# A change to a kernel

A Trainium2 kernel in Tile. Each change is traced through the code before it is run; then its result is given, and at the end why.

## The inputs

From the reference program:

~~~python
D_MODEL = 1024
BATCH = 1
SEQ = 1024
DEPTH = 2
DEC_BATCH = 8
DEC_SEQ = 1
PAST_LEN = 1024
PAGE_SIZE = 128
N_A_LAYERS = DEPTH // 2
N_B_LAYERS = DEPTH - N_A_LAYERS
MIX_WIDTH = D_MODEL
XATTN_HEADS = 4
XATTN_WIDTH = MIX_WIDTH // 4
XATTN_HEAD_DIM = XATTN_WIDTH // XATTN_HEADS
N_MEM = 256
HGRN_WIDTH = MIX_WIDTH - XATTN_WIDTH
HGRN_HEAD_DIM = 128
HGRN_HEADS = HGRN_WIDTH // HGRN_HEAD_DIM
HGRN_CHUNK = 64
SWA_HEAD_DIM = 64
SWA_WIDTH = MIX_WIDTH - XATTN_WIDTH
SWA_HEADS = SWA_WIDTH // SWA_HEAD_DIM
SWA_KV_HEADS = 4
SWA_GROUP = SWA_HEADS // SWA_KV_HEADS
SWA_KV_WIDTH = SWA_KV_HEADS * SWA_HEAD_DIM
WINDOW = 128
ROPE_THETA = 10000.0
D_FF = 4 * D_MODEL
EPS = 1e-6
kernel_name = 'yoco_hgrn2_swa_sink_memxattn_step'
_drawn_inputs = setup_inputs
def setup_inputs(seed: int = 0) -> dict:
    key = jax.random.key(seed)
    ks = iter(jax.random.split(key, 32))
    def nrm(shape, scale):
        return jax.random.normal(next(ks), shape, jnp.float32) * scale
    def gain(shape):
        return 1.0 + 0.05 * jax.random.normal(next(ks), shape, jnp.float32)
    mem_shape_c = (DEPTH, DEC_BATCH, N_MEM, XATTN_HEADS, XATTN_HEAD_DIM)
    swa_shape_c = (DEC_BATCH, WINDOW, SWA_KV_HEADS, SWA_HEAD_DIM)
    return {
        'x_prompt': nrm((BATCH, SEQ, D_MODEL), 1.0),
        'x_sample': nrm((DEC_BATCH, DEC_SEQ, D_MODEL), 1.0),
        'cache_mem_k': nrm(mem_shape_c, 1.0),
        'cache_mem_v': nrm(mem_shape_c, 1.0),
        'state_hgrn': nrm((N_A_LAYERS, DEC_BATCH, HGRN_HEADS, HGRN_HEAD_DIM, HGRN_HEAD_DIM), 0.5),
        'state_swa_k': nrm(swa_shape_c, 1.0),
        'state_swa_v': nrm(swa_shape_c, 1.0),
        'mem_prompt': nrm((BATCH, N_MEM, D_MODEL), 1.0),
        'mem_norm': gain((DEPTH, D_MODEL)),
        'w_mem_kv': nrm((DEPTH, D_MODEL, 2 * XATTN_WIDTH), D_MODEL ** -0.5),
        'w_in_a': nrm((N_A_LAYERS, D_MODEL, 4 * HGRN_WIDTH + XATTN_WIDTH), D_MODEL ** -0.5),
        'lb_logits': nrm((N_A_LAYERS, HGRN_WIDTH), 1.0),
        'hgrn_norm': gain((N_A_LAYERS, HGRN_WIDTH)),
        'w_in_b': nrm((N_B_LAYERS, D_MODEL, SWA_WIDTH + XATTN_WIDTH), D_MODEL ** -0.5),
        'sinks': nrm((N_B_LAYERS, SWA_HEADS), 0.5),
        'kv_norm': gain((D_MODEL,)),
        'w_kv': nrm((D_MODEL, 2 * SWA_KV_WIDTH), D_MODEL ** -0.5),
        'w_out': nrm((DEPTH, MIX_WIDTH, D_MODEL), MIX_WIDTH ** -0.5),
        'norm_pre_mix': gain((DEPTH, D_MODEL)),
        'norm_post_mix': gain((DEPTH, D_MODEL)),
        'norm_pre_mlp': gain((DEPTH, D_MODEL)),
        'norm_post_mlp': gain((DEPTH, D_MODEL)),
        'w_up': nrm((DEPTH, D_MODEL, D_FF), D_MODEL ** -0.5),
        'w_down': nrm((DEPTH, D_FF, D_MODEL), D_FF ** -0.5),
    }
def setup_inputs(seed=0):
    import zlib
    import numpy as np
    out = dict(_drawn_inputs(seed))
    spreads = {}
    factors = {'sinks': 8.0}
    for name, (base, spread) in spreads.items():
        noise = np.random.default_rng([zlib.crc32(name.encode()), seed]).standard_normal(out[name].shape)
        drawn = base * np.exp(spread * noise) if base else spread * noise
        out[name] = __import__('jax').numpy.asarray(drawn.astype(out[name].dtype))
    for name, factor in factors.items():
        out[name] = (out[name] * factor).astype(out[name].dtype)
    return out
~~~

## The kernel

This version passes the check below. Parts that the changes do not touch are left out, as marked.

~~~python
from contextlib import ExitStack
import numpy as np
import concourse.bass as bass
import concourse.tile as tile
from concourse import mybir
from concourse._compat import with_exitstack
F32 = mybir.dt.float32
F32R = mybir.dt.float32r
U8 = mybir.dt.uint8
AF = mybir.ActivationFunctionType
ALU = mybir.AluOpType
AX = mybir.AxisListType
P = 128
D = 1024
KT = D // P
NP_ = 1024
NS = 8
N = NP_ + NS
CH = 344
NCH = 3
# ... lines 21 to 26 left out
def trunk_kernel(ctx, tc, xT, memT, wia, wib, wkk, wkv, wmk, wo, wu, wd, cmk, cmv, sth, ssk, ssv,
                 gains, sinkb, sinkc, cosd, sind, identd, lvmd, swmd,
                 yT, mko, mvo, hpo, kpo, vpo, hso, kso, vso):
    nc = tc.nc
    V, A, T, G, S = nc.vector, nc.scalar, nc.tensor, nc.gpsimd, nc.sync
    uid = [0]
    def nm(s):
        uid[0] += 1
        return f"{s}_{uid[0]}"
    cpool = ctx.enter_context(tc.tile_pool(name="cpool", bufs=1))
    wpool = ctx.enter_context(tc.tile_pool(name="wpool", bufs=1))
# ... lines 38 to 40 left out
    BUFS = {"k": 6, "q": 4, "c": 4, "r": 3, "p": 3, "t": 2, "s": 2, "ct": 5, "sm": 12, "s8": 4,
            "mv": 1, "ph": 1, "cqs": 2, "sq8": 1, "msk": 1, "kn": 1, "kn2": 1}
    def slot(tag, shape=(P, N), dt=F32):
        return spool.tile(list(shape), dt, tag=tag, name=nm(tag), bufs=BUFS[tag])
# ... lines 45 to 57 left out
    def f32(ap):
        return ap.bitcast(F32)
    def tt(eng, out, a, b, op):
        return eng.tensor_tensor(out, a, b, op=op)
# ... lines 62 to 67 left out
    def cs(c):
        return slice(c * CH, (c + 1) * CH)
    def weave(*streams):
        todo = []
        for i, st in enumerate(streams):
            fs, a, b = st if isinstance(st, tuple) else (st, 0.0, 1.0)
            todo += [(a + (b - a) * (j + 0.5) / len(fs), i, j, f) for j, f in enumerate(fs)]
        for *_, f in sorted(todo, key=lambda t: t[:3]):
# ... lines 76 to 79 left out
    G.memset(ones, 1.0)
    eps = const([P, 1], "eps")
    G.memset(eps, EPS)
# ... lines 83 to 95 left out
    vsd = dram([NH, NS, P], "vsd")
    vnd = dram([NS, 256], "vnd")
# ... lines 98 to 109 left out
    def rstd_tok(*accs, square=None):
        st = slot("sm", (P, 4))[:RB]
        ps = psum("ax")
        for i in range(4):
            for n, acc in enumerate(accs):
# ... lines 115 to 120 left out
        A.activation(st, src, AF.Sqrt, bias=eps[:RB], scale=1.0 / D)
# ... lines 122 to 133 left out
    def rstd_cols(R, c, eighth, whole=None):
# ... lines 135 to 138 left out
        sl = slice(bl[0], bl[-1] + 1)
        if whole is not None:
            if c == NCH - 1:
# ... lines 142 to 152 left out
    def split(src, hi, lo, lo_eng):
        A.copy(hi, src)
        tt(lo_eng, lo, src, f32(hi), ALU.subtract)
    def split_gain(src, g, hi, lo):
        A.activation(hi, src, AF.Copy, scale=g)
        V.scalar_tensor_tensor(lo, src, g, f32(hi), op0=ALU.mult, op1=ALU.subtract)
    last_load = [None]
    def load_w(src, tags=None, n=None):
        raw = wpool.tile([P, D], F32, tag="wr", name=nm("wr"), bufs=2)
        if n is None:
            last_load[0] = S.dma_start(raw, src)
        else:
            raw = raw[:, :n * 256]
            S.dma_start(raw.rearrange("p (m f) -> p m f", m=n), src)
        if tags is None:
            w = wpool.tile([P, 2, D], F32R, tag="ws", name=nm("ws"), bufs=3)
# ... lines 169 to 173 left out
        split(raw, hi, lo, G)
# ... lines 175 to 179 left out
    def fold_w(i):
        src, base, nk = FOLDED[i]
        raw, hi, lo = slot("t", (P, D)), slot("s", (P, D), F32R), slot("s", (P, D), F32R)
        S.dma_start(raw, src)
        r = raw.rearrange("p (k f) -> p k f", k=nk)
        tt(G, r, r, gn[:, base:base + nk].unsqueeze(2).to_broadcast([P, nk, D // nk]), ALU.mult)
        split(raw, hi, lo, G)
        for j, t in enumerate((hi, lo)):
            S.dma_start(wfd[i, j], f32(t))
    def load_folded(i, tags=None):
        if tags is None:
            w = wpool.tile([P, 2, D], F32R, tag="ws", name=nm("ws"), bufs=3)
            hi, lo = w[:, 0], w[:, 1]
        else:
            hi, lo = (slot(t, (P, D), F32R) for t in tags)
        for j, t in enumerate((hi, lo)):
            S.dma_start(f32(t), wfd[i, j])
        return hi, lo
# ... lines 198 to 201 left out
    def dense_chunk(w, c, evac, ks=range(KT)):
        ps = psum("dn")[:, :CH]
        ks = list(ks)
        for i, k in enumerate(ks):
            mm3(ps, w[0][:, k * P:(k + 1) * P], w[1][:, k * P:(k + 1) * P], X[:, k, 0, cs(c)], X[:, k, 1, cs(c)],
                i == 0, i == len(ks) - 1)
        evac(c, ps)
    def dense(w, evac, **kw):
        for c in range(NCH):
            dense_chunk(w, c, evac, **kw)
    def mem_load():
        mt = [slot("s", (P, 4, 256)) for _ in range(2)]
# ... lines 214 to 216 left out
    def mem_norm(mt):
        sq = [slot("t", (P, 4, 256)) for _ in range(2)]
# ... lines 219 to 227 left out
    def mem_kv(l, mt, r, out):
        box = {"ps": [psum("ac") for _ in range(2)]}
        def part(kk):
            if kk % 2 == 0:
                box["x"] = xm = [slot("p", (P, 4, 256), F32R) for _ in range(2)]
                for k in range(4):
# ... lines 234 to 236 left out
                    split(t, xm[0][:, k], xm[1][:, k], G)
# ... lines 238 to 243 left out
        def last():
            kvt = slot("s" if l else "k", (P, 2, 512))
            for t in range(2):
                A.copy(kvt[:, t], box["ps"][t])
            S.dma_start(mko[l].rearrange("t p f -> p t f"), kvt[:, :, :256])
            S.dma_start(mvo[l].rearrange("t p f -> p t f"), kvt[:, :, 256:])
            k2 = [slot("k", (P, 4, 256), F32R) for _ in range(2)]
            for p in range(2):
# ... lines 252 to 254 left out
                for e in range(2):
                    src = ps[e * 64:e * 64 + 64, :256]
                    for d in range(2):
                        A.copy(k2[0][d * 64:d * 64 + 64, 2 * p + e], src)
                    for d in range(2):
                        tt(V, k2[1][d * 64:d * 64 + 64, 2 * p + e], src,
                           f32(k2[0][e * 64:e * 64 + 64, 2 * p + e]), ALU.subtract)
            if l == 0:
                mv = slot("mv", (P, 2, 256))
                V.tensor_copy(mv, kvt[:, :, 256:])
                out.extend([k2, mv])
# ... lines 266 to 270 left out
    def cq_pair(w, p, cqs, R):
        qs = [slot("q", (P, NP_), F32R) for _ in range(2)]
        def evac(c, ps):
            lim = CH if c < 2 else NP_ - 2 * CH
            dst = slice(c * CH, c * CH + lim)
            for e in range(2):
                q = qs[e]
                hi, lo = slice(e * 64, e * 64 + 64), slice(64 - e * 64, 128 - e * 64)
                A.copy(q[hi, dst], ps[hi, :lim])
                tt(V, q[lo, dst], ps[hi, :lim], f32(q[hi, dst]), ALU.subtract)
            if c == 2:
                tt(V, cqs[:, p], ps[:, lim:], R[:, -NS:], ALU.mult)
        return qs, w, evac
    class Group:
        def __init__(self, e, box, s1, vsrc, dst, first=False):
# ... lines 286 to 291 left out
        def s2(self):
            self.PT = slot("t", (P, 2, 512))
            for kb in range(2):
# ... lines 295 to 298 left out
                (A.copy if kb else V.tensor_copy)(self.PT[:, kb, js[0] * P:], ps[:, js[0] * P:])
# ... lines 300 to 313 left out
        def s4(self):
# ... lines 315 to 320 left out
            A.copy(o[:, 1], ps)
            S.dma_start(self.dst, o[:, 1])
    def group_steps(gs):
        n = len(gs)
        def step(i):
# ... lines 326 to 329 left out
            yield
# ... lines 331 to 335 left out
        for i in range(-1, n + 2):
            g = step(i)
            out += [lambda g=g: next(g, None)] * 2
        return out
    def run_groups(gs, fill):
        for i, f in enumerate(group_steps(gs)):
            f()
            if i % 2 == 0:
                for f in fill.get(i // 2 - 1, ()):
                    f()
    def mem_groups(p, qs, k2, mv, r8):
        gs = []
        for hf in range(2):
            box = {}
            for e in range(2):
                h = 2 * p + e
                def s1(Pm, den, hf=hf, e=e, h=h):
                    mx = slot("sm", (P, 4))
                    for qq in range(2):
                        ps = psum("ax")
                        for u in range(2):
                            i = hf * 4 + qq * 2 + u
                            o = ps[:, u * 256:(u + 1) * 256]
                            ql = qs[e][:, i * P:(i + 1) * P]
# ... lines 360 to 369 left out
                gs.append(Group(e, box, s1, lambda j, kb, h=h: mv[:, kb, h * 64:h * 64 + 64],
                                mixs[6 + p][:, hf * 512:(hf + 1) * 512]))
        return gs
    def mem_sample(l, cqs, qtag, ktag):
        box = {}
# ... lines 375 to 377 left out
        def start():
            qz = box["q"] = slot(qtag, (P, 576))
            G.memset(qz, 0.0)
            qv = qz[:, :544].rearrange("p (b r) -> p b r", r=68)
            for p in range(2):
                for e in range(2):
                    ro = slice(e * 64, e * 64 + 64)
                    V.tensor_copy(qv[ro, :, p * 34 + e], cqs[ro, p])
# ... lines 386 to 394 left out
        def softmax():
# ... lines 396 to 403 left out
            pz = [chunk_tile(288) for _ in range(2)]
            ps = psum("ax")
            for kb in range(2):
                G.memset(pz[kb], 0.0)
# ... lines 408 to 421 left out
        def out():
# ... lines 423 to 425 left out
            for p in range(2):
                T.transpose(ps[:, p * 32:(p + 1) * 32], avs[:, p * P:(p + 1) * P], ident[:32, :32])
                so = slot("s8", (P, NS))
                for e in range(2):
                    ro = slice(e * 64, e * 64 + 64)
                    V.tensor_copy(so[ro], ps[ro, p * 32:(p + 1) * 32].rearrange("p (b h) -> p h b", h=4)[:, 2 * p + e])
                S.dma_start(mixs[6 + p][:, NP_:], so)
# ... lines 433 to 436 left out
    def lower_bound():
        z = gn[:, G_LB:G_LB + NH]
        e, t = slot("sm", (P, NH)), slot("sm", (P, NH))
        tt(V, e, z, z, ALU.subtract)
# ... lines 441 to 443 left out
        tt(V, lb, e, e, ALU.subtract)
# ... lines 445 to 458 left out
    def proj_f(h, box, R):
        def step(c):
# ... lines 461 to 463 left out
            dense_chunk(w, c, ev)
        return [lambda c=c: step(c) for c in range(NCH)]
# ... lines 466 to 471 left out
    def proj_v(h, box, R):
        def step(c):
# ... lines 474 to 476 left out
            dense_chunk(w, c, ev)
        return [lambda c=c: step(c) for c in range(NCH)]
    def proj_vt(h, box):
        def step(b):
# ... lines 481 to 484 left out
            if b == 2:
                vs = chunk_tile(P)[:NS]
                T.transpose(ps[:NS, :P], vT[:, NP_:], ident)
                V.tensor_copy(vs, ps[:NS, :P])
# ... lines 489 to 493 left out
            A.copy(box["vt"][:, 4 * b:4 * b + 4].rearrange("p c v -> p (c v)"), ps)
        return [lambda b=b: step(b) for b in range(3)]
    def proj_silu(i, box, name, R):
        def step(c):
# ... lines 498 to 504 left out
            dense_chunk(box[name + "w"], c, ev)
        return [lambda c=c: step(c) for c in range(NCH)]
    def proj_smp(h, box, smp):
        def step():
            for i, n in enumerate("fkqg"):
                V.tensor_copy(smp[:, h, i], box[n][:, NP_:])
        return [step]
    def hgrn_head(h, lvm, box, put):
        st = {}
        def tree():
            Tw = st["Tw"] = slot("r")
            Tm = st["T"] = [box["f"][:, :NP_]]
            off = 0
            for lv in range(7):
                n = NP_ >> (lv + 1)
# ... lines 520 to 522 left out
                Tm.append(d)
# ... lines 524 to 531 left out
        def gather(lv):
            m = 1 << lv
            e = early_keys(lv).rearrange("p (a b s t) -> p a b s t", a=4, s=2, t=m)
            for d in range(2):
                A.copy(e[:, :, :, d], blocks(box["k"][:, :NP_], m, 64 // m)[:, :, d, :, d])
        def diag(hf):
# ... lines 538 to 545 left out
            sl = slice(hf * 512, hf * 512 + 512)
            tt(V, q[:, sl], q[:, sl], f[:, sl], ALU.mult)
        def level(lv):
# ... lines 549 to 555 left out
            qv, kv, tv = blocks(q[:, :NP_], m, nb), blocks(k[:, :NP_], m, nb), blocks(st["T"][lv], 1, nb)
            for d in range(2):
# ... lines 558 to 561 left out
                tt(G, o, o, tv[:, :, d, :, late].to_broadcast([P, 4, nb, m]), ALU.mult)
# ... lines 563 to 569 left out
        def keys():
            k = box["k"]
            kt = st["kt"]
            for hf in range(2):
# ... lines 574 to 577 left out
                A.copy(kt[:, 4 * hf:4 * hf + 4].rearrange("p c v -> p (c v)"), ps)
# ... lines 579 to 614 left out
        def gated(hf):
# ... lines 616 to 619 left out
            sl = slice(hf * 512, hf * 512 + 512)
            V.scalar_tensor_tensor(g[:, sl], pt, gain(G_HG, h), g[:, sl], op0=ALU.mult, op1=ALU.mult)
            put(h, sl, g[:, sl])
        return ([tree, lambda: diag(0), lambda: diag(1)] + [lambda lv=lv: level(lv) for lv in range(7)]
                + [keys, lambda: state(0), lambda: state(1), lambda: values(0), lambda: values(1),
                   lambda: gated(0), lambda: gated(1)])
    def hgrn_sample(h, smp, osb):
        box = {}
        def load():
            box["s"], box["v"] = slot("s", (P, NS, P)), slot("s", (P, NS, P))
            load_late(box["s"], sth[:, h].rearrange("b k v -> k b v"))
            S.dma_start(box["v"].rearrange("p b v -> p (b v)"),
                        vsd[h:h + 1].rearrange("o b v -> o (b v)").to_broadcast([P, NS * P]))
        def state():
            ss, vb = box["s"], box["v"]
            tt(V, ss, ss, smp[:, h, 0].unsqueeze(2).to_broadcast([P, NS, P]), ALU.mult)
            tt(G, vb, vb, smp[:, h, 1].unsqueeze(2).to_broadcast([P, NS, P]), ALU.mult)
            tt(V, ss, ss, vb, ALU.add)
            S.dma_start(hso[:, h].rearrange("b k v -> k b v"), ss)
        def out():
            ps = psum("ax")
            for b in range(NS):
                T.matmul(ps[:, b:b + 1], box["s"][:, b], smp[:, h, 2, b:b + 1], start=True, stop=True)
            V.tensor_copy(osb[:, h], ps[:, :NS])
        return [load, state, out]
    def hgrn_sample_out(h0, h1, smp, osb):
        n = (h1 - h0) * NS
# ... lines 647 to 649 left out
        for h in range(h0, h1):
            V.scalar_tensor_tensor(osb[:, h], osb[:, h], gain(G_HG, h), r[:, (h - h0) * NS:(h - h0 + 1) * NS],
# ... lines 652 to 663 left out
    u2 = const([RB, NCH, 4], "u2")
    u4 = const([RB, NCH, 4], "u4")
    def post_norm(Y, c, acc, gpost, hsrc, hdst, nxt, scaled):
        hts, box = [], {}
        def stat():
            for i, n in enumerate((3, 3, 2)):
                ht = slot("s" if i < 2 else "t", (P, 3, CH))
                S.dma_start(ht[:, :n], hsrc[3 * i:3 * i + n, :, cs(c)].rearrange("k p t -> p k t"))
                hts.append(ht)
# ... lines 673 to 678 left out
        def step(k):
            y, h = Y[k][:, cs(c)], hts[k // 3][:, k % 3]
            V.scalar_tensor_tensor(y, y, gain(gpost, k), box["r"], op0=ALU.mult, op1=ALU.mult)
            tt(V if k % 4 == 3 else G, y, y, h, ALU.add)
# ... lines 683 to 686 left out
            if k % 4:
                a = hts[0][:, 0] if k < 4 else hts[1][:, 1]
                tt(V if k < 4 else G, a, a, h, ALU.add)
            hi, lo = X[:, k, 0, cs(c)], X[:, k, 1, cs(c)]
            if scaled:
                split(y, hi, lo, G if k % 4 == 1 else V)
# ... lines 693 to 703 left out
        def next_b():
            if nxt is not None and scaled:
                A.copy(nxt[:, cs(c)], bcast(box["n"]))
        bg.extend([stat, stat_b] + [lambda k=k: step(k) for k in range(KT)] + [stat_next, next_b])
# ... lines 708 to 712 left out
    def out_early(l, box):
        box["Y"] = Y = []
        def load(c):
            ts = []
            for g in (EARLY[:3], EARLY[3:]):
                t = slot("k", (P, 3, CH))
                for i, k in enumerate(g):
                    S.dma_start(t[:, i], mixs[k][:, cs(c)])
                ts.append((g, t))
            for g, t in ts:
                for i, k in enumerate(g):
                    split(t[:, i], X[:, k, 0, cs(c)], X[:, k, 1, cs(c)], G if i == 2 else V)
        def tile(m, c):
            if c == 0:
                Y.append(slot("k"))
                box["w"] = load_w(wo[l, m])
            dense_chunk(box["w"], c, lambda c, ps: A.copy(Y[m][:, cs(c)], ps), ks=EARLY)
        return [lambda c=c: load(c) for c in range(NCH)], [lambda m=m, c=c: tile(m, c) for m in range(ME) for c in range(NCH)]
# ... lines 731 to 733 left out
    def out_late(l, box, ws, hsrc, hdst):
        Y = box["Y"]
        accs = slot("t", (P, NCH, CH))
        Y += [slot(t) for t in ("q", "q", "k", "k")]
        def full(m, c):
            def ev(c, ps):
                A.copy(Y[m][:, cs(c)], ps)
                sumsq(accs[:, c], Y[m][:, cs(c)], m == ME, G if m % 2 else V)
            dense_chunk(ws[1 + m - ME], c, ev, ks=EARLY + LATE)
        def rest(m, c):
            ps = psum("dn")[:, :CH]
            w = ws[0]
            for i, k in enumerate(LATE):
# ... lines 747 to 750 left out
            sumsq(accs[:, c], y, False, V if m % 2 else G)
        for c in range(NCH):
# ... lines 753 to 756 left out
    def out_proj(l, hsrc, hdst, gate):
        ws = [load_w(wo[l, m], tags=None if m < 3 else U_TAGS[m - 3]) for m in range(KT)]
        groups = ((6, 7, 0), (1, 2, 3), (4, 5))
        order = (6, 7, 0, 1, 2, 3, 4, 5)
        for c in range(NCH):
            for g in groups:
                t = slot("k", (P, 3, CH))
                for i, k in enumerate(g):
# ... lines 765 to 767 left out
        accs = slot("t", (P, NCH, CH))
        def ev(m):
            def f(c, ps):
                A.copy(Y[m][:, cs(c)], ps)
                sumsq(accs[:, c], Y[m][:, cs(c)], m == 0, V if m % 2 else G)
            return f
        for c in range(NCH):
            for m in range(KT):
                dense_chunk(ws[m], c, ev(m), ks=order)
                tick()
            post_norm(Y, c, accs[:, c], G_POSTMIX + 8 * l, hsrc, hdst, G_PREMLP + 8 * l, False)
    def mlp(l, hsrc, hdst, nxt, side=()):
# ... lines 780 to 782 left out
        def up_ev(g, j):
            tags = U_TAGS[(4 * g + j) % 5]
            hi, lo = slot(tags[0], (P, N), F32R), slot(tags[1], (P, N), F32R)
            u[g, j] = (hi, lo)
            def ev(c, ps):
                r = chunk_tile()
                A.activation(r, ps, AF.Relu)
                A.activation(hi[:, cs(c)], r, AF.Square)
                tt(G, r, r, r, ALU.mult)
                tt(V, lo[:, cs(c)], r, f32(hi[:, cs(c)]), ALU.subtract)
            return ev
        def up(g, j):
            w = load_w(wu[l, 4 * g + j])
            dense(w, up_ev(g, j))
        def dn_ev(g, m, acc=None):
            def ev(c, ps):
                y = Y[m][:, cs(c)]
                if g == 0:
                    A.copy(y, ps)
                else:
                    tt(V, y, y, ps, ALU.add)
                if acc is not None:
                    sumsq(acc[:, c], y, m == 0, V if m % 2 else G)
            return ev
        def dn_chunk(w, g, m, c, ev):
            ps = psum("dn")[:, :CH]
            for j in range(4):
                o = (m % 2) * 512 + j * P
                hi, lo = u[g, j]
                mm3(ps, w[0][:, o:o + P], w[1][:, o:o + P], hi[:, cs(c)], lo[:, cs(c)], j == 0, j == 3)
            ev(c, ps)
        def dn_pair(g, m2, accs=None):
            w = load_w(wd[l, g, m2])
            for m in (2 * m2, 2 * m2 + 1):
                for c in range(NCH):
                    dn_chunk(w, g, m, c, dn_ev(g, m, accs))
        ws = [load_w(wu[l, j]) for j in range(3)]
        evs = [up_ev(0, j) for j in range(3)]
        for c in range(NCH):
            for j in range(3):
                dense_chunk(ws[j], c, evs[j])
                tick(2)
        up(0, 3)
        side = list(side)
        for g in range(NG - 1):
            up(g + 1, 0)
            for m2 in range(4):
                dn_pair(g, m2)
                if side and m2 % 2:
                    side.pop(0)()
            for j in range(1, 4):
                up(g + 1, j)
        g = NG - 1
        accs = slot("t", (P, NCH, CH))
        ws = [load_w(wd[l, g, m2], tags=None if m2 < 3 else U_TAGS[(4 * NG) % 5]) for m2 in range(4)]
        for c in range(NCH):
            for m in range(KT):
                dn_chunk(ws[m // 2], g, m, c, dn_ev(g, m, accs))
                tick()
            post_norm(Y, c, accs[:, c], G_POSTMLP + 8 * l, hsrc, hdst, nxt, True)
    def swa_values(wv, vt, kvn, c, r1):
        for i in ((0, 1), (2, 3, 4), (5, 6, 7, 8))[c]:
            t0, rows = (i * P, P) if i < 8 else (960, 72)
            ps = psum("dn")
            for k in range(KT):
                w = wv[k // 4]
                o = (k % 4) * 256
                mm3(ps[:rows, :256], X[:, k, 0, t0:t0 + rows], X[:, k, 1, t0:t0 + rows],
                    w[0][:, o:o + 256], w[1][:, o:o + 256], k == 0, k == KT - 1)
            if i < 8:
                A.activation(vt[i // 4][:, i % 4], ps[:, :256], AF.Copy, scale=r1[:, i:i + 1])
            else:
                A.activation(kvn[64:72], ps[64:72, :256], AF.Copy, scale=r1[64:72, 8:9])
            tick()
        if c == NCH - 1:
            S.dma_start(vpo, vt[1][:, 3])
            S.dma_start(vso[:, 127, :], kvn[64:72])
            S.dma_start(vnd, kvn[64:72])
    def raw_tile(w):
        raw = slot("r")
        return raw, w, lambda c, ps: A.copy(raw[:, cs(c)], ps)
    def rope(raw, cosb, sinb):
        rot = slot("r")
# ... lines 866 to 888 stand in the diff
            if c == 0:
# ... lines 890 to 898 stand in the diff
            for hf in range(2):
                sl = slice(hf * 512, hf * 512 + 512)
                for e in range(2):
                    q = qs[e]
# ... lines 903 to 909 stand in the diff
        for hf in range(2):
            box = {}
            for e in range(2):
                hh = 2 * p + e
                kvh = 2 * j + e
                def s1(Pm, den, hf=hf, e=e, hh=hh):
                    kh, kl = ks[e]
                    mx, es = slot("sm", (P, 4)), slot("sm", (P, 4))
                    for qq in range(2):
                        bank = psum("ax")
                        todo = []
                        for jj in (2 * qq, 2 * qq + 1):
                            i = 4 * hf + jj
                            k0, off = (i - 1, 0) if i else (0, P)
                            n = 256 - off
                            ps = bank[:, (jj % 2) * 256:(jj % 2) * 256 + n]
                            ql = qs[e][:, i * P:(i + 1) * P]
                            T.matmul(ps, ql, kh[:, k0 * P:k0 * P + n], start=True, stop=False)
                            T.matmul(ps, ql, kl[:, k0 * P:k0 * P + n], start=False, stop=True)
                            todo.append((jj, off, ps))
                        for jj, off, ps in todo:
                            V.tensor_tensor_reduce(
                                out=Pm[:, jj, off:], in0=ps, in1=swm[:, jj % 2, off:], scale=0.125,
                                scalar=snkb[:, hh:hh + 1], op0=ALU.add, op1=ALU.max, accum_out=mx[:, jj:jj + 1])
                    V.tensor_scalar(mx, mx, -1.0, None, op0=ALU.mult)
                    A.activation(es, mx, AF.Exp, bias=snkb[:, hh:hh + 1])
                    for jj in range(4):
                        off = P if 4 * hf + jj == 0 else 0
                        A.activation(Pm[:, jj, off:], Pm[:, jj, off:], AF.Exp, bias=mx[:, jj:jj + 1],
                                     accum_out=den[:, jj:jj + 1])
                    tt(V, den, den, es, ALU.add)
                def vsrc(jj, kb, hf=hf, kvh=kvh):
                    blk = 4 * hf + jj - 1 + kb
                    return vt[blk // 4][:, blk % 4, kvh * 64:kvh * 64 + 64]
                gs.append(Group(e, box, s1, vsrc, mixs[p][:, hf * 512:(hf + 1) * 512], first=hf == 0))
        return gs
    def swa_sample(qss, knew):
        box = {}
        def load_k(j):
            kc = box["k", j] = slot("k", (P, NS, P))
            load_late(kc[:, :, 0:127], ssk[j, :, :, 1:])
            V.tensor_copy(kc[:, :, 127], knew[:, j])
            S.dma_start(kso[j], kc)
        def load_v(bg):
            vc = box["v", bg] = slot("s", (P, 4, 256))
            load_late(vc[:127], ssv[4 * bg:4 * bg + 4, 1:, :].rearrange("b t f -> t b f"))
            S.dma_start(vc[127:128], vnd[4 * bg:4 * bg + 4].rearrange("(o b) f -> o b f", o=1))
        def start(j):
            qz = box["q", j] = slot("r", (P, 864))
            G.memset(qz, 0.0)
            qv = qz.rearrange("p (b r) -> p b r", r=108)
            for g in range(3):
                for e in range(2):
                    ro = slice(e * 64, e * 64 + 64)
                    V.tensor_copy(qv[ro, :, j * 6 + 2 * g + e], qss[ro, 3 * j + g])
        def score(j):
            if j == 0:
                box["sc"] = psum("ac")
            sc = box["sc"]
            for b in range(NS):
                T.matmul(sc[:96, :P], box["q", j][:, b * 96:(b + 1) * 96], box["k", j][:, b],
                         start=j == 0 and b == 0, stop=j == 1 and b == 7)
        def softmax():
            sc = box["sc"]
            pm = chunk_tile(P)[:96]
            sm = slot("sm", (P, 6))[:96]
            V.reduce_max(sm[:, 0:1], sc[:96, :P], axis=AX.X)
            V.tensor_scalar(sm[:, 1:2], sm[:, 0:1], 0.125, snkc, op0=ALU.mult, op1=ALU.max)
            V.tensor_scalar(sm[:, 2:3], sm[:, 1:2], -1.0, None, op0=ALU.mult)
            A.activation(sm[:, 3:4], snkc, AF.Exp, bias=sm[:, 2:3])
            A.activation(pm, sc[:96, :P], AF.Exp, bias=sm[:, 2:3], scale=0.125, accum_out=sm[:, 4:5])
            tt(V, sm[:, 4:5], sm[:, 4:5], sm[:, 3:4], ALU.add)
            V.reciprocal(sm[:, 5:6], sm[:, 4:5])
            V.tensor_scalar(pm, pm, sm[:, 5:6], None, op0=ALU.mult)
            pz = box["pz"] = slot("r", (P, 864))
            G.memset(pz, 0.0)
            ps = psum("ax")
            T.transpose(ps[:, :96], pm, ident[:96, :96])
            V.tensor_copy(pz.rearrange("p (b r) -> p b r", r=108)[:, :, 0:12],
                          ps[:, :96].rearrange("p (b h) -> p b h", h=12))
# ... lines 990 to 996 left out
        def out():
            avs = chunk_tile(256)[:96]
            V.tensor_copy(avs, box["av"][:96, :256])
            so = slot("sq8", (P, 6, NS))
            ps = psum("ax")
            for j in range(2):
                T.transpose(ps[:, j * 96:(j + 1) * 96], avs[:, j * P:(j + 1) * P], ident[:96, :96])
                for e in range(2):
                    ro = slice(e * 64, e * 64 + 64)
                    V.tensor_copy(so[ro, 3 * j:3 * j + 3],
                                  ps[ro, j * 96:(j + 1) * 96].rearrange("p (b q g e) -> p q e g b", q=2, g=3, e=2)[:, j, e])
            S.dma_start(mixs[0:6, :, NP_:].rearrange("t p b -> p t b"), so)
# ... lines 1009 to 1012 left out
    accs = slot("k", (P, NCH, CH))
    r8, r1 = const([P, 8], "r8"), const([P, 9], "r1")
    H = []
    def x_load(c):
        h = [slot(t, (P, 3, CH)) for t in (("c", "r", "p"), ("c", "r", "p"), ("c", "c", "r"))[c]]
        for i, n in enumerate((3, 3, 2)):
            S.dma_start(h[i][:, :n], xT[3 * i:3 * i + n, :, cs(c)].rearrange("k p t -> p k t"))
        H.append(lambda k, h=h: h[k // 3][:, k % 3])
    def x_split(c):
        for k in range(KT):
            split_gain(H[c](k), gain(G_PREMIX, k), X[:, k, 0, cs(c)], X[:, k, 1, cs(c)])
        for k in range(KT):
            sumsq(accs[:, c], H[c](k), k == 0, G if k % 2 else V)
        A.copy(R[:, cs(c)], bcast(spread(rstd_tok(accs[:, c]))))
        rstd_cols(R, c, r8)
    R = slot("c")
    cqs = slot("cqs", (P, 2, NS))
    x_load(0)
    f0, k0, w0, ev0 = f_tile(0, R)
    x_load(1)
    qsA, w1, ev1 = cq_pair(load_w(wia[24]), 0, cqs, R)
    v0, w2, ev2 = v_tile(0, R)
    x_load(2)
    x_split(0)
    mt = mem_load()
    lvm = load_consts()
    for c in range(NCH):
        if c:
            x_split(c)
        dense_chunk(w0, c, ev0)
        dense_chunk(w1, c, ev1)
        dense_chunk(w2, c, ev2)
    S.dma_start(vso[:, 0:127, :], ssv[:, 1:, :])
    lower_bound()
    mr = mem_norm(mt)
    kv0, box1 = [], {}
    weave(mem_kv(0, mt, mr, kv0))
    cq1 = []
    def cq1_step(c):
        if c == 0:
            cq1.extend(cq_pair(load_w(wia[25]), 1, cqs, R))
        dense_chunk(cq1[1], c, cq1[2])
    boxes = [{} for _ in range(NH)]
    boxes[0].update(f=f0, k=k0, vT=v0)
    weave(mem_kv(1, mt, mr, None), [lambda c=c: cq1_step(c) for c in range(NCH)])
    smp = slot("ph", (P, NH, 4, NS))
    osb = slot("sq8", (P, NH, NS))
    def put_dram(h, sl, src):
        S.dma_start(mixs[h][:, sl], src)
    k2, mv = kv0
    weave(group_steps(mem_groups(0, qsA, k2, mv, r8) + mem_groups(1, cq1[0], k2, mv, r8)),
          proj_vt(0, boxes[0]) + proj_v(1, boxes[1], R))
    weave(proj_gate(0, boxes[0]) + proj_silu(0, boxes[0], "q", R) + proj_silu(3 * NH, boxes[0], "g", R)
          + proj_smp(0, boxes[0], smp), proj_vt(1, boxes[1]))
    ms = mem_sample(0, cqs, "p", "k")
    for h in range(NH - 1):
        b, n = boxes[h], boxes[h + 1]
        dense_steps = proj_f(h + 1, n, R) + proj_gate(h + 1, n)
        if h:
            dense_steps += proj_v(h + 1, n, R)
        q = proj_silu(h + 1, n, "q", R)
        dense_steps += q[:1] + (proj_vt(h + 1, n) if h else []) + q[1:]
        dense_steps += proj_silu(3 * NH + h + 1, n, "g", R) + proj_smp(h + 1, n, smp)
        weave(hgrn_head(h, lvm, b, put_x if h + 1 == NH - 1 else put_dram), dense_steps,
              (hgrn_sample(h, smp, osb), 0.0, 0.8), ms[4 * h - 4:4 * h] if h else [])
    osm = hgrn_sample_out(0, NH - 2, smp, osb)
    S.dma_start(mixs[0:NH - 2, :, NP_:].rearrange("t p b -> p t b"), osm)
    R2 = slot("q")
    h = NH - 1
    obox = {}
    loads, tiles = out_early(0, obox)
    wl = []
    for f in loads[:1]:
        f()
    weave(hgrn_head(h, lvm, boxes[h], put_x), (loads[1:], 0.0, 0.1), tiles,
          (hgrn_sample(h, smp, osb), 0.0, 0.6), ([lambda: wl.extend(out_late_w(0))], 0.85, 1.0))
    osm = hgrn_sample_out(NH - 2, NH, smp, osb)
    for i, k in enumerate(LATE):
        put_x(k, slice(NP_, N), osm[:, i])
    out_late(0, obox, wl, xT, hs[0])
    mlp(0, hs[0], hs[1], R2, [lambda i=i: fold_w(i) for i in range(len(FOLDED))])
    kvn = slot("ph", (72, 256))
    cqs = slot("cqs", (P, 2, NS))
    qss = slot("sq8", (P, 6, NS))
    swm = slot("msk", (P, 2, 256))
    load_late(swm, swmd)
    kr, w0, ev0 = raw_tile(load_folded(0))
    wv = [load_folded(2 + i) for i in range(2)]
    vt = [slot("c", (P, 4, 256)) for _ in range(2)]
    knew = slot("kn", (P, 2, NS))
# ... lines 1103 to 1108 stand in the diff
    k2 = [slot("k", (P, 4, 256), F32R) for _ in range(2)]
    for c in range(NCH):
# ... lines 1111 to 1117 stand in the diff
        tick()
        if c == 1:
            tick(len(bg))
            load_late(mv, mvd)
            for i in range(2):
# ... lines 1123 to 1131 stand in the diff
            cq1.extend(cq_pair(load_folded(5), 1, cqs, rn))
        dense_chunk(cq1[1], c, cq1[2])
    K1 = []
    def k1_step(c):
        if c == 0:
# ... lines 1137 to 1147 stand in the diff
    for p in range(3):
        groups += gsw[p]
    groups += mem_groups(1, cq1q, k2, mv, r8)
# ... lines 1151 to 1158 stand in the diff
    for i, fs in enumerate(swa_sample(qss, knew)):
        fill.setdefault(26 + i, []).extend(fs)
    run_groups(groups, fill)
    gate = last_load[0]
    out_proj(1, hs[1], hs[2], gate)
    mlp(1, hs[2], yT, None)
    tick(len(bg))
_SINK_ORDER = [3 * (2 * j + e) + g for j in range(2) for g in range(3) for e in range(2)]
def _alternate(t):
    t = t.reshape(NP_ // P, P, *t.shape[1:]).copy()
    t[1::2] = t[1::2, ::-1]
    return t.reshape(NP_, *t.shape[2:])
def _layout(i):
    def tiles(w):
        k, m = w.shape
        return np.ascontiguousarray(w.reshape(k // P, P, m // P, P).transpose(2, 1, 0, 3)).reshape(m // P, P, k)
    def feat(g):
        return np.ascontiguousarray(g.reshape(-1, P).T)
    d = {}
    x = np.concatenate([_alternate(i["x_prompt"][0]), i["x_sample"][:, 0]], 0)
    d["xT"] = np.ascontiguousarray(x.T).reshape(KT, P, N)
    d["memT"] = np.ascontiguousarray(i["mem_prompt"][0].T).reshape(KT, P, 256)
    d["wia"] = tiles(i["w_in_a"][0])
    perm = np.concatenate([np.arange(64) + 64 * h for h in _SINK_ORDER])
    wb = i["w_in_b"][0]
    d["wib"] = tiles(np.concatenate([wb[:, :768][:, perm], wb[:, 768:]], 1))
    d["wkk"] = tiles(i["w_kv"][:, :256])
    d["wkv"] = np.ascontiguousarray(i["w_kv"][:, 256:].reshape(2, 4, P, 256).transpose(0, 2, 1, 3)).reshape(2, P, D)
    d["wmk"] = np.ascontiguousarray(i["w_mem_kv"].reshape(2, KT, P, 512).transpose(0, 2, 1, 3)).reshape(2, P, 4, D)
    wout = i["w_out"]
    d["wo"] = np.stack([tiles(wout[0]), tiles(np.concatenate([wout[1][:768][perm], wout[1][768:]], 0))])
    d["wu"] = np.stack([tiles(i["w_up"][l]) for l in range(2)])
    wdn = i["w_down"].reshape(2, 8, 4, P, 4, 2, P)
    d["wd"] = np.ascontiguousarray(wdn.transpose(0, 1, 4, 3, 5, 2, 6)).reshape(2, 8, 4, P, D)
    d["cmk"] = np.ascontiguousarray(i["cache_mem_k"].reshape(2, 4, 2, 256, 2, P).transpose(0, 1, 5, 2, 4, 3)).reshape(2, 4, P, D)
    d["cmv"] = np.ascontiguousarray(i["cache_mem_v"].reshape(2, 4, 2, 2, P, 256).transpose(0, 1, 4, 2, 3, 5)).reshape(2, 4, P, D)
    d["sth"] = i["state_hgrn"][0]
    d["ssk"] = np.ascontiguousarray(i["state_swa_k"].reshape(NS, P, 2, P).transpose(2, 3, 0, 1))
    d["ssv"] = i["state_swa_v"].reshape(NS, P, 256)
    d["gains"] = np.ascontiguousarray(np.concatenate(
        [feat(i[k]) for k in ("mem_norm", "lb_logits", "hgrn_norm", "kv_norm", "norm_pre_mix", "norm_post_mix",
                              "norm_pre_mlp", "norm_post_mlp")], 1))
    sk = i["sinks"][0][_SINK_ORDER]
    d["sinkb"] = np.ascontiguousarray(sk)
    d["sinkc"] = np.tile(sk, NS).reshape(96, 1)
    f = np.float32
    inv = f(10000.0) ** (-np.arange(32, dtype=f) / f(32))
    pos = np.concatenate([_alternate(np.arange(NP_)), np.full(NS, 1024)]).astype(f)
    ang = pos[None, :] * inv[:, None]
    c, s = np.cos(ang).astype(f), np.sin(ang).astype(f)
    d["cosd"] = np.ascontiguousarray(np.concatenate([c, c, c, c], 0))
    d["sind"] = np.ascontiguousarray(np.concatenate([-s, s, -s, s], 0))
    d["identd"] = np.eye(P, dtype=f)
    r = np.arange(P)
    lv = []
    for l in range(7):
        m = 1 << l
        bit = (r // m) % 2
        for early in range(2):
            t = r[bit != early]
            lv.append(((r[:, None] // (2 * m)) == (t[None, :] // (2 * m))) & (bit[:, None] == early))
    d["lvmd"] = np.ascontiguousarray(np.concatenate(lv, 1).astype(f))
    a, b = r[:, None], r[None, :]
    seen = [np.concatenate(m, 1) for m in ((a + b < P - 1, b <= a), (a + b > P - 1, b >= a))]
    d["swmd"] = np.where(np.stack(seen, 1), f(0), f(-1e37)).astype(f)
    return d
_OUTS = [("yT", (KT, P, N)), ("mko", (2, 2, P, 256)), ("mvo", (2, 2, P, 256)), ("hpo", (NH, P, P)),
         ("kpo", (2, P, P)), ("vpo", (P, 256)), ("hso", (NS, NH, P, P)), ("kso", (2, P, NS, P)), ("vso", (NS, P, 256))]
def _build(arrays):
    import concourse.bacc as bacc
    nc = bacc.Bacc("TRN2", target_bir_lowering=False, num_devices=1)
    args = [nc.dram_tensor(n, a.shape, mybir.dt.from_np(a.dtype), kind="ExternalInput").ap() for n, a in arrays.items()]
    args += [nc.dram_tensor(n, s, F32, kind="ExternalOutput").ap() for n, s in _OUTS]
    with tile.TileContext(nc, schedule_with_timeline_sim=True) as tc:
        trunk_kernel(tc, *args)
    return nc
def _results(r):
    y = r["yT"].reshape(D, N).T
    return (_alternate(y[:NP_]).reshape(1, NP_, D), np.ascontiguousarray(y[NP_:]).reshape(NS, 1, D),
            r["mko"].reshape(2, 1, 256, 4, 64), r["mvo"].reshape(2, 1, 256, 4, 64),
            r["hpo"].reshape(1, 1, NH, P, P),
            np.ascontiguousarray(r["kpo"].reshape(256, P).T[::-1]).reshape(1, P, 4, 64), np.ascontiguousarray(r["vpo"][::-1]).reshape(1, P, 4, 64),
            r["hso"].reshape(1, NS, NH, P, P), np.ascontiguousarray(r["kso"].transpose(2, 3, 0, 1)).reshape(NS, P, 4, 64), r["vso"].reshape(NS, P, 4, 64))
# ... lines 1242 to 1247 left out
~~~

## The check

Each version is built for the chip and then run in the instruction-level simulator with its race detector on. The run must end, and the outputs must be finite and agree with the reference within bounds. A version can fail by a data race, a semaphore race, a deadlock, NaN or inf, wrong values, a read of memory that it has not written, or a refusal by the build. The simulator fills memory that was never written with NaN and refuses most reads of bytes that still belong to an earlier tile. Tile gives a tile its slot at its first write; tiles of one tag take their slots in the order in which the code first writes them, while other ready work may be reordered; a deadlock over slots is found when the kernel is built.

## Change 1, to the kernel above

~~~diff
--- before.py
+++ after.py
@@ -866,23 +866,26 @@
         for b in range(4):
             o = (b ^ 1) * 32
             S.dma_start(rot[b * 32:b * 32 + 32], raw[o:o + 32])
+        tt(V, raw, raw, cosb, ALU.mult)
+        yield
         tt(G, rot, rot, sinb, ALU.mult)
-        tt(V, raw, raw, cosb, ALU.mult)
         tt(V, raw, raw, rot, ALU.add)
-    def swa_keys(j, kr, cosb, sinb, knew):
-        rope(kr, cosb, sinb)
-        S.dma_start(kpo[j], kr[:, NP_ - P:NP_])
-        V.tensor_copy(knew[:, j], kr[:, NP_:])
-        ks = []
-        for e in range(2):
-            kh, kl = slot("k", (P, NP_), F32R), slot("k", (P, NP_), F32R)
-            ro = slice(e * 64, e * 64 + 64)
-            for d in range(2):
-                A.copy(kh[d * 64:d * 64 + 64], kr[ro, :NP_])
-            for d in range(2):
-                tt(G if d else V, kl[d * 64:d * 64 + 64], kr[ro, :NP_], f32(kh[ro]), ALU.subtract)
-            ks.append((kh, kl))
-        return ks
+        yield
+    def swa_keys(j, kr, cosb, sinb, knew, ks):
+        turn = rope(kr, cosb, sinb)
+        def split_keys():
+            next(turn)
+            S.dma_start(kpo[j], kr[:, NP_ - P:NP_])
+            V.tensor_copy(knew[:, j], kr[:, NP_:])
+            for e in range(2):
+                kh, kl = slot("k", (P, NP_), F32R), slot("k", (P, NP_), F32R)
+                ro = slice(e * 64, e * 64 + 64)
+                for d in range(2):
+                    A.copy(kh[d * 64:d * 64 + 64], kr[ro, :NP_])
+                for d in range(2):
+                    tt(G if d else V, kl[d * 64:d * 64 + 64], kr[ro, :NP_], f32(kh[ro]), ALU.subtract)
+                ks.append((kh, kl))
+        return [lambda: next(turn), split_keys]
     def swa_query(p, cosb, sinb, qss, qs):
         box = {}
         def chunk(c):
@@ -890,9 +893,12 @@
                 box["t"] = raw_tile(load_folded(6 + p, None if p else ("p", "p")))
             qr, w, ev = box["t"]
             dense_chunk(w, c, ev)
-            if c < NCH - 1:
-                return
-            rope(qr, cosb, sinb)
+            if c == NCH - 1:
+                box["turn"] = rope(qr, cosb, sinb)
+                next(box["turn"])
+        def split_q():
+            qr = box["t"][0]
+            next(box["turn"])
             V.tensor_copy(qss[:, p], qr[:, NP_:])
             for e in range(2):
                 qs.append(slot("q", (P, NP_), F32R))
@@ -903,7 +909,7 @@
                     hi, lo = slice(e * 64, e * 64 + 64), slice(64 - e * 64, 128 - e * 64)
                     A.copy(q[hi, sl], qr[hi, sl])
                     tt(V if e else G, q[lo, sl], qr[hi, sl], f32(q[hi, sl]), ALU.subtract)
-        return [lambda c=c: chunk(c) for c in range(NCH)]
+        return [lambda c=c: chunk(c) for c in range(NCH)] + [split_q]
     def swa_groups(p, qs, ks, vt, swm):
         j = p // 3
         gs = []
@@ -1103,6 +1109,8 @@
     cosb, sinb = slot("c"), slot("c")
     load_late(cosb, cosd)
     load_late(sinb, sind)
+    ks = [[], []]
+    keys = swa_keys(0, kr, cosb, sinb, knew, ks[0])
     Q = [[] for _ in range(6)]
     q = [swa_query(p, cosb, sinb, qss, Q[p]) for p in range(6)]
     mv = slot("mv", (P, 2, 256))
@@ -1111,7 +1119,8 @@
         dense_chunk(w0, c, ev0)
         tick()
         if c == 2:
-            ks = [swa_keys(0, kr, cosb, sinb, knew), []]
+            keys[0]()
+            dense_chunk(w1, c, ev1)
         rstd_cols(R2, c, r8, r1)
         swa_values(wv, vt, kvn, c, r1)
         q[0][c]()
@@ -1123,9 +1132,12 @@
                 load_late(f32(k2[i]), k2d[i])
             tt(V, cosb, cosb, R2, ALU.mult)
             tt(G, sinb, sinb, R2, ALU.mult)
-    rn = slot("kn2", (P, NS))
-    V.tensor_copy(rn, R2[:, NP_:])
-    qs, w1, ev1 = cq_pair(load_folded(1), 0, cqs, rn)
+            rn = slot("kn2", (P, NS))
+            V.tensor_copy(rn, R2[:, NP_:])
+            qs, w1, ev1 = cq_pair(load_folded(1), 0, cqs, rn)
+            for i in range(2):
+                dense_chunk(w1, i, ev1)
+    keys[1]()
     cq1 = []
     def cq1_step(c):
         if c == 0:
@@ -1137,11 +1149,16 @@
             K1.extend(raw_tile(load_folded(4)))
         dense_chunk(K1[1], c, K1[2])
         if c == NCH - 1:
-            ks[1].extend(swa_keys(1, K1[0], cosb, sinb, knew))
+            K1.extend(swa_keys(1, K1[0], cosb, sinb, knew, ks[1]))
+            K1[3]()
     for c in range(NCH):
         dense_chunk(w1, c, ev1)
-    steps = (q[1] + q[2] + [lambda c=c: cq1_step(c) for c in range(NCH)] + [lambda c=c: k1_step(c) for c in range(NCH)]
-             + q[3] + q[4] + q[5])
+    steps = [[] for _ in range(22)]
+    for i, fs in enumerate((q[1], q[2], [lambda c=c: cq1_step(c) for c in range(NCH)],
+                            [lambda c=c: k1_step(c) for c in range(NCH)] + [lambda: K1[4]()], q[3], q[4], q[5])):
+        for j, f in enumerate(fs):
+            steps[3 * i + j].append(f)
+    steps[0].append(q[0][3])
     groups = mem_groups(0, qs, k2, mv, r8)
     cq1q = []
     gsw = [swa_groups(p, Q[p], ks[p // 3], vt, swm) for p in range(6)]
@@ -1151,8 +1168,8 @@
     for p in range(3, 6):
         groups += gsw[p]
     fill = {}
-    for i, f in enumerate(steps):
-        fill.setdefault(int(i * 1.25), []).append(f)
+    for i, fs in enumerate(steps):
+        fill.setdefault(int(i * 1.25), []).extend(reversed(fs))
     fill.setdefault(int(8 * 1.25), []).append(lambda: cq1q.extend(cq1[0]))
     for i, f in enumerate(mem_sample(1, cqs, "r", "k")):
         fill.setdefault(20 + i // 2, []).append(f)
~~~

### Trace

1. Inventory, in diff order.
 - `rope` becomes a generator. The first part has the DMAs into `rot` (tag "r") and `raw *= cosb`; the second has `rot *= sinb` and the add.
 - `swa_keys` takes `ks` and returns two callables. The second does `kpo`, `knew` and the four "k" tiles.
 - `swa_query` starts the rotation in chunk 2. A fourth step, `split_q`, finishes it and fills two "q" tiles.
 - Setup: `ks = [[], []]`, with `keys` built before the loop.
 - Loop, c == 2: `keys[0]()` and `dense_chunk(w1, c, ev1)`.
 - Loop, c == 1: `rn` (tag "kn2"), `cq_pair(load_folded(1), 0, cqs, rn)` (tags "ws", "q") and `dense_chunk(w1, i, ev1)` for i = 0, 1 (PSUM tag "dn").
 - After the loop: `keys[1]()`. The old `for c in range(NCH): dense_chunk(w1, c, ev1)` remains as context.
 - `k1_step` calls `K1[3]()`; `steps` becomes 22 lists; `fill` extends with reversed lists.

2. Generator split of `rope`. `swa_keys` calls `rope(...)`, whose body does not start until `next`. `keys[0]` runs the first part at c == 2, after `dense_chunk(w0, 2, ev0)` has written the last columns of `kr`. `keys[1]` runs `next(turn)` again: `rot *= sinb`, then `raw += rot`. The DMAs into `rot` read `raw` before `raw *= cosb` in trace order, as before, so the write-after-read dependency is traced. The trailing `yield` keeps the second `next` from raising StopIteration. `kr` is rotated before `kpo` and `knew` read it. This closes.

3. Does `cosb` carry the right scale at `keys[0]`? `tt(V, cosb, cosb, R2, ALU.mult)` is in the c == 1 branch and `keys[0]()` is at c == 2. The old order was the same. `rn` copies `R2[:, NP_:]`, columns 1024 to 1031. `tt(V, cosb, cosb, R2, ...)` in the same branch already reads the full width of `R2`, and both come after `tick(len(bg))`, which drains the background steps that write `R2`. No earlier read is introduced.

4. Tag "r", bufs 3. Around c == 2 the tiles are `kr`, `qr` of query 0, `rot` of the keys and `rot` of query 0: four. The fourth waits for one of the first three. `rot` of the keys is released by `raw += rot` in `keys[1]`, which needs only the key DMAs, `kr` and `sinb`, and first-writes no "r" tile. That instruction can be issued although it is later in the code, so no cycle closes through "r".

5. Tag "ws", `bufs=3`. The tiles first written from `load_folded(0)` on:
 - ws #1: `kr, w0, ev0 = raw_tile(load_folded(0))`, last read by `dense_chunk(w0, 2, ev0)`.
 - ws #2 and #3: `wv = [load_folded(2 + i) for i in range(2)]`. `swa_values` reads `wv[k // 4]` for k = 0..7, last for i = 8 at c == 2.
 - Query 0 uses `load_folded(6 + p, None if p else ("p", "p"))`, so it takes "p" slots and no "ws".
 - ws #4: `load_folded(1)`, now traced at c == 1. `w = wpool.tile([P, 2, D], F32R, tag="ws", ..., bufs=3)` and its first write is the DMA from `wfd[1, 0]`.
 In the earlier version ws #4 came after the loop, when the last readers of #1 to #3 had all been traced.

6. Can ws #4 get a slot at c == 1? Trips by hand.
 - c = 0: `dense_chunk(w0, 0)`, `swa_values` i = 0, 1, q[0][0].
 - c = 1: `dense_chunk(w0, 1)`, `swa_values` i = 2, 3, 4, q[0][1], then the branch: the load of ws #4, `dense_chunk(w1, 0)`, `dense_chunk(w1, 1)`.
 - c = 2: `dense_chunk(w0, 2)`, `keys[0]`, `dense_chunk(w1, 2)`, `swa_values` i = 5..8.
 At the branch all three slots are held by tiles with reads still ahead, at c = 2. A release depends on all accessors of the tile. So ws #4 is written only after either `dense_chunk(w0, 2)` or the i = 5..8 value matmuls.

7. Can those c = 2 matmuls be pulled ahead of the blocked work? Their operands in SBUF are `X` and the resident weights, so on those alone they could. Each also needs a PSUM tile: `ps = psum("dn")[:, :CH]` in `dense_chunk` and `ps = psum("dn")` in `swa_values`. Tiles of one tag are first written in code order. Call the "dn" tile of `dense_chunk(w1, 0)` A, and that of `dense_chunk(w0, 2)` B.
 - A's first write is a matmul that reads `w1[0]`, so it waits for the DMA into ws #4.
 - That DMA waits for a "ws" slot, hence for a matmul into B (w0) or into the still later "dn" tiles of i = 5..8 (wv).
 - B and all those later tiles may be first written only after A.
 The circle closes: A → ws #4 → release of #1, #2 or #3 → B or later → A.

8. Could the number of "dn" banks open it? The definition of `psum` is left out. The cycle uses the order of first writes in the tag, not a shortage of banks, so no count helps. Could the release come from an older tile? Slots of the earlier MLP's weights were already recycled to #1 to #3; only three exist, and #1 to #3 are all read before the branch, in c = 0 and c = 1, so each must hold its own slot.

9. Does the passing code elsewhere hold a fourth "ws" tile? `mlp` opens with `ws = [load_w(wu[l, j]) for j in range(3)]` and loads the fourth in `up(0, 3)` after all chunks of the three. Its last group and `out_proj` divert the fourth weight with `tags=None if m2 < 3 else ...` and `tags=None if m < 3 else ...`. Three live "ws" tiles is the ceiling there, consistent with step 5.

10. Duplicate work after the loop: chunks 0..2 of `w1` are computed again into `qs` and `cqs[:, 0]`. `evac` only overwrites from `ps`, and the expression `ps * R` does not accumulate, so values would repeat. It does keep ws #4 live longer.

11. Step table. Seven groups with stride 3: the last is i = 6, j = 3, index 21, within 22. `steps[0]` becomes [q[1][0], q[0][3]]; reversed, `split_q` of query 0 runs before query 1 starts. At index 12, `K1[4]()` sits with q[3][0] likewise (group 3 ends at 9 + 3). Each finishing step follows its chunk 2. Nothing faulty there.

12. Weighing. Values, generator order and fill order close. The one fault is the fourth "ws" tile requested at c == 1 while all three slots wait on c == 2 matmuls whose "dn" tiles stand behind the blocked ones. It depends on no timing, and a cycle over slots is found while the kernel is built, before any data is computed. The forecast is a deadlock.

Verdict before the run: it deadlocks (chance of passing: 4 in 100).

### Result

The version deadlocked.

~~~text
DeadlockException: Deadlock detected!
Tile wr_1879_15541 (needed by I-15542, InstDMACopy from kernel.py::163) is waiting for a slot of tag 'wr' of pool 'wpool' (bufs=2); all of that tag's slots are held by wr_1875_15531, wr_1877_15536.
Tile ws_1432_12649 (needed by I-12650, InstDMACopy from kernel.py::196) is waiting for a slot of tag 'ws' of pool 'wpool' (bufs=3); all of that tag's slots are held by ws_1394_12281, ws_1396_12285, ws_1397_12288.
If the tiles on a line above must be live at the same time, raise bufs= for their tag or give some of them another tag.
  line 1262, in kernel: nc = _build(arrays)
  line 1249, in _build: with tile.TileContext(nc, schedule_with_timeline_sim=True) as tc:
~~~

## Trying a fix

Steps 5 to 7 found this: `ws_1432_12649` at line 196 is the weight of `load_folded(1)`, and `ws_1394`, `ws_1396`, `ws_1397` are `w0` and `wv`. The `wr` line likely follows from it. The early weight needs slots outside "ws"; both "s" slots are free after `tick(len(bg))`.

~~~diff
--- before.py
+++ after.py
@@ -1135,5 +1135,5 @@
             rn = slot("kn2", (P, NS))
             V.tensor_copy(rn, R2[:, NP_:])
-            qs, w1, ev1 = cq_pair(load_folded(1), 0, cqs, rn)
+            qs, w1, ev1 = cq_pair(load_folded(1, ("s", "s")), 0, cqs, rn)
             for i in range(2):
                 dense_chunk(w1, i, ev1)
~~~

The two "s" slots were last used by `post_norm`, whose readers precede the branch, so the first "dn" tile for `w1` no longer waits for a later matmul. Both halves fit slots of unchanged size. The repeated chunks after the loop rewrite equal values. Remaining risk is a left-out user of "s", or the new order in tag "q", where `cq1` comes before `Q[2]`; the printed readers close no circle there. Chance of passing: 84 in 100.

The patched version passed the check.

The run confirms that the two "s" slots serve `w1` and that the new order in tag "q" closes no circle; the patched version was not run on a chip. The patch cures the fault and keeps every part of the change. It gives up two "s" slots until the last chunk of `w1`, which the loop after the main loop computes again. That no left-out line used "s" there was a guess; the run met no such conflict.

## Why change 1 failed

The rule that decides the case comes from the check's statement: a tile gets its slot at its first write, and tiles of one tag are first written in code order. A load may therefore not need a slot whose release stands behind, in the "dn" order, the matmuls that wait for that load. Before the change, `load_folded(1)` stood after the loop, behind the last reads of all three "ws" tiles.

On a chip. The build stops while the instructions are being ordered, so no program exists and nothing reaches a chip.

The trace in hindsight. The forecast was right, and steps 5, 6 and 7 decide it. The message confirms the tag, `bufs=3` and three holders. One word in step 11 is false: `likewise`. `steps[12]` is [`K1[4]`, `q[3][0]`], so `reversed` runs `q[3][0]` before `K1[4]()`, while at index 0 it puts `split_q` first; the forecast does not rest on this. The definition of `psum` is left out, and step 8 rightly needed only the order of first writes, not a bank count. What steps 4, 10 and 11 let pass, namely the four tiles of tag "r", the repeated chunks and the table of 22 lists, stands unchanged in the patched version, which passed. The trace did not foresee the `wr` line, which likely follows from the same block.

To carry over. When a weight load moves into an earlier loop trip, count the tiles of its tag that later trips still read. If none is free, check whether the matmuls that would free one write PSUM tiles of the same tag as the blocked matmuls and come later in code order.
